# A change to a kernel

A Trainium2 kernel in raw Bass. Each change is traced through the code before it is run; then its result is given, and at the end why.

## The inputs

From the reference program:

~~~python
D_MODEL = 1024
BATCH = 1
SEQ = 256
DEPTH = 2
HEAD_DIM = 64
N_HEAD_SLOTS = D_MODEL // HEAD_DIM
MIX_WIDTH = N_HEAD_SLOTS * HEAD_DIM
HEADS_PER_MIXER = N_HEAD_SLOTS // 2
KV_HEADS = 2
GROUP = HEADS_PER_MIXER // KV_HEADS
HQ = HEADS_PER_MIXER * HEAD_DIM
KVW = KV_HEADS * HEAD_DIM
Q_BLOCK = 128
NSA_CMP_LEN = 32
NSA_CMP_STRIDE = 16
NSA_SEL_LEN = 64
NSA_SEL_TOP = 8
NSA_WINDOW = 512
NSA_FORCE = 1e4
SWA_WINDOW = 128
MOBA_BLOCK = 256
MOBA_TOP = 3
MOBA_Q_CHUNK = 32
REL_BUCKETS = 32
REL_MAX_DIST = 128
D_FF = ((8 * D_MODEL // 3 + 255) // 256) * 256
RMS_EPS = 1e-6
NEG = -1e30
AB_WIDTH = HQ + 6 * KVW + 3 * HEADS_PER_MIXER + HQ + 2 * KVW
CD_WIDTH = HQ + 2 * KVW + 3 * HQ
N_EVEN = (DEPTH + 1) // 2
N_ODD = DEPTH // 2
DEPTH_2 = 1
MIX_WIDTH_2 = D_MODEL
ATTN_WIDTH = MIX_WIDTH_2 // 2
N_Q_HEADS = ATTN_WIDTH // HEAD_DIM
N_KV_HEADS = 2
KV_WIDTH = N_KV_HEADS * HEAD_DIM
TOK_WIDTH = MIX_WIDTH_2 - ATTN_WIDTH
N_TOK_HEADS = TOK_WIDTH // HEAD_DIM
CHUNK = 128
def setup_inputs(seed=0):
    out = dict(first_inputs(seed))
    for name, value in second_inputs(seed + 1).items():
        if name != "x":
            out[name + "_2"] = value
    return out
def setup_inputs(seed=0):
    import zlib
    import numpy as np
    out = dict(_drawn_inputs(seed))
    spreads = {}
    factors = {'swa_sinks': 8.0,
     'b_ada_2': 5.744,
     'g_norm1_2': 5.083,
     'g_q_2': 8.0,
     'g_k_2': 8.0,
     'g_tok_v_2': 8.0,
     'b_s_2': 8.0,
     'g_attn_out_2': 7.397,
     'g_tok_out_2': 7.247,
     'g_norm2_2': 5.274,
     'b_conv_2': 8.0}
    for name, (base, spread) in spreads.items():
        noise = np.random.default_rng([zlib.crc32(name.encode()), seed]).standard_normal(out[name].shape)
        drawn = base * np.exp(spread * noise) if base else spread * noise
        out[name] = __import__('jax').numpy.asarray(drawn.astype(out[name].dtype))
    for name, factor in factors.items():
        out[name] = (out[name] * factor).astype(out[name].dtype)
    return out
~~~

## The kernel

This version passes the check below. Parts that the changes do not touch are left out, as marked.

~~~python
import math
from contextlib import ExitStack
import numpy as np
import concourse.bass as bass
from concourse import mybir
F32 = mybir.dt.float32
F32R = mybir.dt.float32r
ALU = mybir.AluOpType
ACT = mybir.ActivationFunctionType
AX = mybir.AxisListType.X
P = 128
D = 1024
KT = D // P
S = 256
QT = S // P
HD = 64
H = 8
G = 2
FF = 2816
FT = FF // P
REL = 32
NCMP, CLEN, CSTR = 15, 32, 16
EPS = 1e-6
BIG = 1e30
UW = 1024
COPIES = 16
# ... lines 27 to 33 left out
for _name, _n in (("ab", AB_UNITS), ("f0", FFN_UNITS), ("cd", CD_UNITS), ("f1", FFN_UNITS),
                  ("sb", SB_UNITS), ("f2", FFN_UNITS)):
    BASE[_name] = _p
    _p += _n
# ... lines 38 to 60 stand in the diff
JOBS = [job for n, job in enumerate(MODS) if n not in ON_TENSOR]
JOBS_END = {"start": len(JOBS)}
for _name, _parts in (("ab", ((1, SCALE), (1, SHIFT), (0, GATE))),
# ... lines 64 to 70 left out
    JOBS_END[_name] = len(JOBS)
JOBS_DONE = {(m, j // KT): d + 1 for d, (m, j) in enumerate(JOBS)}
def rel_bucket(dist):
    n = np.maximum(dist, 0)
    nf = np.maximum(n, 1).astype(np.float32)
    large = 16 + (np.log(nf / np.float32(16)) / np.float32(math.log(8.0)) * np.float32(16)).astype(np.int32)
    return np.where(n < 16, n, np.minimum(large, 31))
def shape_constants():
    c = np.zeros((P, CONST_COLS), np.float32)
    def put(name, a):
        at, n = CONST[name]
        a = np.asarray(a, np.float32).reshape(a.shape[0], -1)
        assert a.shape[1] == n, name
        c[:a.shape[0], at:at + n] = a
# ... lines 85 to 103 left out
    put("sin", np.sin(ang))
    tri = np.where(i[:, None] < i[None, :], 0.0, -BIG)
    put("stickmask", np.concatenate([tri, np.zeros((P, P)), tri], 1))
    q = np.arange(S)
# ... lines 108 to 114 stand in the diff
        for m in range(NCMP):
# ... lines 116 to 131 stand in the diff
    def inc(self, ins):
        ins.then_inc(self.sem, 1)
# ... lines 134 to 143 left out
def build_program(nc, A):
    with ExitStack() as ctx:
        def sb(name, shape, dt=F32):
            return ctx.enter_context(nc.sbuf_tensor(name, shape, dt))
        def sem(name):
            return ctx.enter_context(nc.semaphore(name))
# ... lines 150 to 156 left out
        crow = sb("crow", [P, 2, D])
        proj = sb("proj", [P, 13, S])
# ... lines 159 to 167 stand in the diff
        sn = sb("sn", [P, 2, 512])
        pr = sb("pr", [P, 2, 512])
        pt = sb("pt", [P, 2, 512])
        sq = sb("sq", [P, 2, 512])
        lnms = sb("lnms", [P, S])
        rstd = sb("rstd", [P, S])
# ... lines 174 to 177 left out
        con = sb("con", [P, CONST_COLS])
        par = sb("par", [P, PARAM_COLS])
# ... lines 180 to 198 left out
        bank = [ctx.enter_context(nc.psum_tensor(f"bank{i}", [P, 512], F32)) for i in range(8)]
        def const(name, rows=P):
            at, n = CONST[name]
            return con[0:rows, at:at + n]
        def param(name, rows=P):
# ... lines 204 to 210 stand in the diff
        cvec = param("c")
# ... lines 212 to 224 stand in the diff
        unit_used = [sem(f"unit_used{i}") for i in range(3)]
# ... lines 226 to 228 left out
        mod_used = sem("mod_used")
        c_landed = sem("c_landed")
        shift_psum = sem("shift_psum")
        kc_zero = sem("kc_zero")
        cw_landed = sem("cw_landed")
        table_half = sem("table_half")
        table_out = sem("table_out")
        strips_landed = sem("strips_landed")
        wst_landed = sem("wst_landed")
        misc_psum = sem("misc_psum")
        misc_taken = sem("misc_taken")
# ... lines 240 to 242 left out
        rstd_ready = sem("rstd_ready")
# ... lines 244 to 247 left out
        crow_psum = sem("crow_psum")
        crow_ready = sem("crow_ready")
# ... lines 250 to 253 left out
        h_ready = sem("h_ready")
# ... lines 255 to 330 left out
        out_ready = sem("out_ready")
# ... lines 332 to 338 stand in the diff
        SCALED0 = {"cd": 0, "sb": 18}
# ... lines 340 to 342 left out
        AB_NUMBER = {e: n for n, e in enumerate(AB_PROJ)}
# ... lines 344 to 350 stand in the diff
            t, tiles = (s // 2, ((5, 2, 0), (5, 3, 1))[s % 2]) if s < 8 else (s - 8, (9, 4, 2))
# ... lines 352 to 371 left out
        cs = lnms[:, :]
# ... lines 373 to 431 left out
        start_slots += [modbuf[:, 0, :], proj_flat[:, 0:D], proj_flat[:, D:2 * D], strips_flat[:, D:2 * D],
# ... lines 433 to 439 stand in the diff
                return 16 * ((d - JOBS_END["start"]) // 2 + 1)
            return 16 * ((d - JOBS_END["ab"]) // 4 + 1)
        def job_buffer(d):
            if d < JOBS_END["start"]:
# ... lines 444 to 472 left out
        def bcast(ap, shape):
            return ap.broadcast_to(shape)
# ... lines 475 to 482 left out
        def _(sp):
# ... lines 484 to 493 left out
            def load_job(d):
# ... lines 495 to 498 left out
                else:
                    sp.wait_ge(unit_used[d - JOBS_END["start"]], 1)
                dst, landed, _ = job_buffer(d)
                sp.dma_start(dst, A["mods"][d + len(ON_TENSOR)]).then_inc(landed, 16)
            def load_start_job(q):
                if 11 <= q < 15:
                    sp.wait_ge(mod_used, q - 8)
                sp.dma_start(start_slots[q], A["mods"][q]).then_inc(start_full[q], 16)
            def load_start_unit(e):
                sp.dma_start(start_units[e], A["weights"][e]).then_inc(unit_full[e], 16)
            class Cursor:
                job = JOBS_END["start"]
            def jobs_upto(n):
# ... lines 512 to 551 stand in the diff
                                 A["cmp_w"][1][:, n * CLEN // 2:(n + 1) * CLEN // 2]).then_inc(cw_landed, 16)
            for p in range(12, 14):
                load_unit(p)
            for s in range(AB_STEPS):
                if s == 6:
                    sp.dma_start(con[:, CONST_FIRST:], A["consts"][:, CONST_FIRST:]).then_inc(con_landed, 16)
                for e in AB_FILL[s]:
# ... lines 559 to 584 left out
            for e in range(4, SB_UNITS):
                load_unit(BASE["sb"] + e + RING)
                jobs_upto(JOBS_END["f1"] + min(KT, 2 * e // 3))
                if e == 4:
                    sp.dma_start(wst, A["w_s"]).then_inc(wst_landed, 16)
            ffn("f2")
            for b in range(4):
                sp.wait_ge(out_ready, b + 1)
                sp.dma_start(A["out"][:, 2 * b:2 * b + 2, :], tt[:, 2 * b:2 * b + 2, :]).then_inc(out_stored, 16)
            sp.wait_ge(out_stored, 64)
        @block.gpsimd
        def _(pool):
# ... lines 597 to 608 stand in the diff
            chain = Count(act_done)
            def link(ins):
                chain.inc(ins)
                act.wait_ge(chain.sem, chain.now())
# ... lines 613 to 615 left out
            def split_high(p, i=None):
# ... lines 617 to 625 left out
                nc.scalar.activation(wH[:, slot, :], raw[:, slot, :], ACT.Copy).then_inc(hi_ready[c], 1)
            def split_upto(n):
                while hi.at < min(n, N_UNITS):
                    split_high(hi.at)
                    hi.at += 1
            def norm_rstd(n):
                act.wait_ge(sq_used, 4 * n + 4)
                link(nc.scalar.activation(lnms[:, :], bank[6][:, 0:S], ACT.Ln, bias=epst[:, 0:1], scale=1.0 / D))
                nc.scalar.activation(rstd[:, :], lnms[:, :], ACT.Exp, scale=-0.5).then_inc(rstd_ready, 1)
            def squares(n, ready, src):
                if n > 0:
# ... lines 637 to 647 stand in the diff
                squares(n, lambda b: act.wait_ge(x_landed[b // 2], 16) if a == 0 else act.wait_ge(x_ready, KT * (a - 1) + 2 * b + 2),
                        lambda b: xfl[:, b * 512:(b + 1) * 512])
                norm_rstd(n)
            def first_row(k):
                act.wait_ge(xr_ready, k // 2 + 1)
                act.wait_ge(mod_used, ON_VECTOR.index(2 * k) + 1)
                if 2 * k + 1 in ON_TENSOR:
                    act.wait_ge(shift_psum, ON_TENSOR.index(2 * k + 1) + 1)
                    link(nc.scalar.activation(mv[:, 0, k:k + 1], bank[6][:, S:S + 1], ACT.Identity,
                                              bias=modb[:, 0, k:k + 1]))
                else:
                    act.wait_ge(mod_used, ON_VECTOR.index(2 * k + 1) + 1)
# ... lines 660 to 716 left out
            def ffn(phase, norm, a):
# ... lines 718 to 773 left out
                if phase == "f0":
                    act.wait_ge(c_landed, 32)
                    nc.scalar.activation(crow[:, 1, :], crow[:, 1, :], ACT.Silu).then_inc(csil_ready, 1)
                nc.scalar.preload_act_table_set("natural_log_exp_and_others")
# ... lines 778 to 786 stand in the diff
                nc.scalar.activation(pt[:, n, :], bank[(2, 7)[n]][:, :],
                                     ACT.Copy).then_inc(misc_taken if n else table_half, 1)
            first_high(0)
# ... lines 790 to 798 stand in the diff
                src, dst = ab_neg_tile(b), ab_prob_tile(b)
# ... lines 800 to 806 left out
                if b >= 16:
                    h = ab_head(b)
                    nc.scalar.activation(sinkx[:, h, :], nm[:, b, :], ACT.Exp,
                                         bias=param("sinks")[:, h:h + 1]).then_inc(sink_exp, 1)
            def ab_weigh(s):
                act.wait_ge(weights_ready, s + 1)
                for b in (2 * s, 2 * s + 1):
                    p = ab_prob_tile(b)[:, 0:P]
                    nc.scalar.activation(p, p, ACT.Copy, scale=sm[:, b, 0:1]).then_inc(weighed_first, 1)
            def ab_take_pt(b):
# ... lines 817 to 819 left out
                nc.scalar.activation(pt[:, b % 2, 0:384], ab_turn_bank(b)[:, 0:384], ACT.Copy).then_inc(pt_ready, 1)
            def ab_features_high(f):
# ... lines 822 to 825 left out
                dst = aH[:, f, :] if f < 4 else hH[:, f - 4, 0:S]
                nc.scalar.activation(dst, ab_o_bank(f)[:, 0:S], ACT.Copy).then_inc(fT_high, 1)
# ... lines 828 to 834 stand in the diff
            nc.scalar.activation(gwH[:, :, :].rearrange("p k n -> p (k n)"), param("wga"),
                                 ACT.Copy).then_inc(gw_ready, 1)
            ab_take(2)
            for q in range(QT):
                if q == 0:
                    act.wait_ge(v_psum, 1)
                else:
# ... lines 842 to 853 stand in the diff
                    ab_take_pt(2 * s - 4)
# ... lines 855 to 858 left out
                if s == 5:
                    act.wait_ge(pcT_psum, 1)
                    nc.scalar.activation(pcT, bank[3][:, 0:S].rearrange("p (q n) -> p q n", q=QT),
                                         ACT.Copy).then_inc(pcT_ready, 1)
# ... lines 863 to 885 left out
            def stick_log(h):
                act.wait_ge(zabs_ready, h + 1)
                link(nc.scalar.activation(stick_sp[h % 2], stick_sp[h % 2], ACT.Exp, scale=-1.0))
                nc.scalar.activation(stick_sp[h % 2], stick_sp[h % 2], ACT.Ln,
                                     bias=ones[:, 0:1]).then_inc(zlog_ready, 1)
# ... lines 891 to 920 left out
                nc.scalar.activation(tt[:, n % 2, :], unit_tile("sb", e), ACT.Square,
                                     bias=ucol[:, e % 2:e % 2 + 1]).then_inc(qk_sq, 1)
                finish_unit("sb", e, unit_tile("sb", e))
# ... lines 924 to 959 left out
                finish_unit("sb", e, unit_tile("sb", e), ACT.Gelu_apprx_tanh)
# ... lines 961 to 968 left out
            finish_unit("sb", 10, unit_tile("sb", 10))
# ... lines 970 to 1025 left out
        def _(dve):
            chain = Count(dve_done)
            def link(ins):
                chain.inc(ins)
                dve.wait_ge(chain.sem, chain.now())
# ... lines 1031 to 1041 left out
            def split_upto(n):
                while lo.at < min(n, N_UNITS):
                    split_low(lo.at)
                    lo.at += 1
# ... lines 1046 to 1066 left out
            def take(name):
                dve.wait_ge(misc_psum, misc[name] + 1)
            def taken(ins):
                ins.then_inc(misc_taken, 1)
# ... lines 1071 to 1087 left out
            def add_pair(n, b):
                buf = squares_buffer(n, b)
                dve.wait_ge(sq_ready, 4 * n + b + 1)
                V.tensor_tensor(buf[:, 0:S], buf[:, 0:S], buf[:, S:2 * S], ALU.add).then_inc(pair_ready, 1)
# ... lines 1092 to 1123 left out
            def take_unit(phase, e, scale=1.0):
# ... lines 1125 to 1131 left out
                if scale == 1.0:
                    ins = V.tensor_tensor(dst, src, rstd[:, :], ALU.mult)
                else:
                    ins = V.scalar_tensor_tensor(out=dst, in0=src, scalar=scale, in1=rstd[:, :], op0=ALU.mult, op1=ALU.mult)
# ... lines 1136 to 1164 left out
            def take_o(j, a0, col, signal=None):
                dve.wait_ge(pv_done, a0 + H)
                for q in range(QT):
                    dst = otok[:, q, col:col + 512].rearrange("p (h d) -> p h d", d=HD)
                    src = bank[2 * (j % 2) + q][:, :].rearrange("p (h d) -> p h d", d=HD)
                    ins = V.tensor_tensor(dst, src, bcast(rg[:, :, q:q + 1], [P, H, HD]), ALU.mult)
# ... lines 1171 to 1179 left out
            def ffn(phase, m):
# ... lines 1181 to 1185 left out
                def step(t):
# ... lines 1187 to 1201 left out
                    else:
# ... lines 1203 to 1210 left out
                        for n in range(2):
                            z = sq[:, t % 2, n * S:(n + 1) * S]
                            dst = pr[:, t % 2, n * S:(n + 1) * S]
# ... lines 1214 to 1217 left out
                        for n in range(2):
                            z = sq[:, t % 2, n * S:(n + 1) * S]
                            dst = pr[:, t % 2, n * S:(n + 1) * S]
                            ins = V.scalar_tensor_tensor(out=dst[:, 0:S - 1], in0=z[:, 1:S],
# ... lines 1222 to 1241 left out
                    step(t)
# ... lines 1243 to 1248 stand in the diff
            V.scalar_tensor_tensor(out=sc1[:, 0:4, :], in0=modb[:, 0:4, KT:2 * KT], scalar=1.0, in1=nw[:, :, 0],
                                   op0=ALU.add, op1=ALU.mult)
# ... lines 1251 to 1255 left out
            def first_norm(b):
                V.tensor_tensor(tt[:, 2 * b:2 * b + 2, :], x[:, 2 * b:2 * b + 2, :],
                                bcast(rstd[:, :].unsqueeze(1), [P, 2, S]), ALU.mult).then_inc(xr_ready, 1)
            def first_low(k):
# ... lines 1260 to 1267 stand in the diff
            jobs_upto(2)
# ... lines 1269 to 1275 left out
            jobs_upto(JOBS_END["start"])
            for k in range(2, 6):
                first_low(k)
# ... lines 1279 to 1290 stand in the diff
            split_upto(8)
            take("gates")
            taken(V.tensor_copy(gates_f, bank[7][0:24, 0:S]))
            split_upto(9)
            def compressed_input(e, n):
                dve.wait_ge(proj_done, e + 1)
                base_ap = proj[:, e, :]
                win = bass.AP(base_ap.tensor, base_ap.offset, [list(base_ap.ap[0]), [1, CLEN], [CSTR, NCMP]])
                V.tensor_tensor(pt[:, n, :].rearrange("p (l n) -> p l n", n=16)[:, :, 0:NCMP], win,
                                bcast(param("pe").unsqueeze(2), [P, CLEN, NCMP]), ALU.add).then_inc(kpe_ready, 1)
            def ab_neg(b):
                h, dst = ab_head(b), ab_neg_tile(b)
# ... lines 1303 to 1306 left out
                bk = ab_score_bank(b)
# ... lines 1308 to 1311 left out
            def ab_weigh(s):
                t, sums = ab_heads(s)[0], sm[:, 2 * s:2 * s + 2, :]
                if s < 8:
                    dve.wait_ge(prob_ready, 2 * s + 2)
                    link(V.reciprocal(sums, sums))
                    gates = gt[:, :, :].rearrange("p q (g t j) -> p t j g q", g=G, j=3)[:, t, 1 + s % 2]
                    ins = V.tensor_tensor(sums, sums, gates, ALU.mult)
# ... lines 1319 to 1331 left out
                V.tensor_tensor(low, ab_o_bank(f)[:, 0:S], high.bitcast(F32), ALU.subtract).then_inc(fT_ready, 1)
# ... lines 1333 to 1344 stand in the diff
                    ab_weigh(s - 1)
# ... lines 1346 to 1348 left out
                        ab_features_low(f)
# ... lines 1350 to 1355 stand in the diff
                    link(V.tensor_copy(kc[0:HD, 0, 0:NCMP], bank[7][0:HD, 0:NCMP]))
                    taken(V.tensor_copy(kc[HD:P, 1, 0:NCMP], bank[6][HD:P, 0:NCMP]))
# ... lines 1358 to 1362 left out
                if s == 2:
                    take("vrep")
                    rep = bank[7][:, 0:P].rearrange("p (g d) -> p g d", g=G)
                    for t in range(4):
                        hm = bcast(const("headmask").rearrange("p (g t) -> p t g", g=G)[:, t].unsqueeze(2), [P, G, HD])
                        ins = V.tensor_tensor(vcb(t).rearrange("p (g d) -> p g d", g=G), rep, hm, ALU.mult)
# ... lines 1369 to 1378 stand in the diff
                    s3 = cs.rearrange("p (r n) -> p r n", n=16)
                    link(V.tensor_reduce(cm[:, 0, :], s3, AX, ALU.min))
                    V.tensor_tensor(s3, s3, bcast(cm[:, 0, :].unsqueeze(2), [P, 16, 16]),
# ... lines 1382 to 1412 left out
            for e in range(18):
# ... lines 1414 to 1420 stand in the diff
                take_unit("cd", e, CD_SCALE[e])
                split_upto(base + e + 6)
# ... lines 1423 to 1522 left out
            link(V.tensor_scalar(qgain[:, 0:1], param("gqk")[:, 0:1], 0.125, None, ALU.mult))
# ... lines 1524 to 1529 left out
                        link(V.tensor_scalar(out, src, param("gqk")[:, 1:2], None, ALU.mult))
# ... lines 1531 to 1577 left out
            for q in range(QT):
                ins = V.tensor_tensor(otok[:, q, 0:512].rearrange("p (h d) -> p h d", d=HD),
# ... lines 1580 to 1612 left out
        def _(pe):
# ... lines 1614 to 1621 left out
            def misc_free(name):
                if misc[name] > 0:
                    pe.wait_ge(misc_taken, misc[name])
            def sum_square(n, b):
                if b == 0 and n >= 1:
                    pe.wait_ge(rstd_ready, n)
# ... lines 1628 to 1634 stand in the diff
                mm(bank[6][:, 0:S], ones, buf[:, 0:S], start=(b == 0), stop=False, skip_group_check=True)
                mm(bank[6][:, 0:S], ones, buf[:, S:2 * S], start=False, stop=(b == 3),
# ... lines 1637 to 1652 left out
            def first_pair(p0, outs, a, width):
# ... lines 1654 to 1657 left out
                for k in range(KT):
                    pe.wait_ge(h_ready, KT * a + k + 1)
                    for e in range(2):
                        cols = slice(k * P, (k + 1) * P)
# ... lines 1662 to 1739 left out
            def keep_clock(bk, n):
                for _ in range(n):
                    mm(bk[:, 384:512], ident, ones, start=True, stop=True, skip_group_check=True)
# ... lines 1743 to 1788 left out
            def scores(a, h, qtile, ktile):
                r = slice((h // 4) * HD, (h // 4 + 1) * HD)
                q, k = proj[r, qtile + h % 4, :], proj[r, ktile, :]
                bk = bank[4 + slot_of(a)]
# ... lines 1793 to 1802 left out
            def first_columns(e, k):
                if k == 0:
                    pe.wait_ge(unit_full[e], 16)
                pe.wait_ge(row_ready, k + 1)
                last = mm(proj_bank("ab", e)[:, 0:S], start_units[e][:, k * P:(k + 1) * P], tt[:, k, :],
                          start=(k == 0), stop=(k == KT - 1), skip_group_check=True)
                if k == KT - 1:
                    last.then_inc(unit_used[e], 1)
            def first_values(k):
                if k == 0:
                    for e in range(3, 6):
                        pe.wait_ge(unit_full[e], 16)
                cols = slice(k * P, (k + 1) * P)
                for q in range(QT):
                    out = bank[q][:, 0:384].rearrange("p (c n) -> p c n", c=3)
                    row = tt[:, k, q * P:(q + 1) * P]
                    if q == 0 or k < KT - 1:
                        last = mm(out, row, start_values[:, :, cols], start=(k == 0), stop=(k == KT - 1),
                                  skip_group_check=True)
                        if k == KT - 1:
                            last.then_inc(v_psum, 1)
                    else:
                        for c in range(3):
# ... lines 1826 to 1860 stand in the diff
                first_values(k)
            def compress(name, n):
                pe.wait_ge(cw_landed, 32 if n == 0 else 96)
                pe.wait_ge(kpe_ready, n + 1)
                misc_free(name)
                win = pt[:, n, :].rearrange("p (l n) -> p l n", n=16)
                for l in range(CLEN):
                    for g in range(G):
# ... lines 1869 to 1877 left out
                last.then_inc(misc_psum, 1)
# ... lines 1879 to 1892 left out
            def ab_scores(s):
                t, qt, kt, _ = ab_heads(s)
# ... lines 1895 to 1917 left out
            def ab_pv(s):
                t, _, _, vcol = ab_heads(s)
# ... lines 1920 to 1927 left out
                cols = [slice(i * HD, (i + 1) * HD) for i in range(2)]
# ... lines 1929 to 1940 left out
            def ab_out(e):
# ... lines 1942 to 1949 left out
                for m in range(KT):
                    last = three(bank[2 + m // 2][:, (m % 2) * S:(m % 2 + 1) * S], wH[:, slot, m * P:(m + 1) * P],
                                 wL[:, slot, m * P:(m + 1) * P], high, low, kt == 0 and m % 2 == 0, kt == 7)
# ... lines 1953 to 1978 stand in the diff
                if s == 3:
                    misc_free("cscore")
# ... lines 1981 to 1987 left out
                    last.then_inc(misc_psum, 1)
# ... lines 1989 to 2025 left out
            def stick_z(h):
                r = slice((h % 2) * HD, (h % 2 + 1) * HD)
                q, k = proj[r, 5 + h // 2, :], proj[r, 9 + h // 2, :]
                bk = bank[5]
                if h >= 1:
                    pe.wait_ge(zabs_ready, h)
# ... lines 2032 to 2038 stand in the diff
                    pe.wait_ge(proj_done, PROJ0["cd"] + 15)
# ... lines 2040 to 2062 left out
            def stick_suffix(h):
# ... lines 2064 to 2066 left out
                bk, w = bank[7], stick_sp[h % 2]
# ... lines 2068 to 2226 left out
def kernel(**inputs):
# ... lines 2228 to 2250 left out
    wga = w[:, cuts["ga"]:cuts["ga"] + 24]
# ... lines 2252 to 2278 left out
    params = np.zeros((P, PARAM_COLS), np.float32)
    def put(name, v, rows=P, at=0):
        c0 = PARAM[name][0] + at
        params[:rows, c0:c0 + v.shape[1]] = v
# ... lines 2283 to 2290 left out
    put("gout", tiles(a["g_attn_out_2"][0]))
    put("gout", tiles(a["g_tok_out_2"][0]), at=4)
    put("gqk", np.tile(a["g_q_2"][0], 2)[:, None])
    put("gqk", np.tile(a["g_k_2"][0], 2)[:, None], at=1)
    put("gtokv", np.tile(a["g_tok_v_2"], (P, 1)))
    put("sinks", np.tile(a["swa_sinks"], (P, 1)))
    put("pe", np.tile(a["nsa_cmp_pe"][0].T, (2, 1)))
    put("wga", wga.reshape(KT, P, 24).transpose(1, 0, 2).reshape(P, -1))
    cw = np.concatenate([a["w_conv_2"][0], a["b_conv_2"]], 0)
    cw = cw.reshape(4, 2, FT, P).transpose(3, 2, 1, 0)
# ... lines 2301 to 2326 stand in the diff
                                                a["nsa_cmp_wv"][0].transpose(1, 0, 2)])),
# ... lines 2328 to 2330 left out
    aps = {n: nc.dram_tensor(f"in_{n}", v.shape, F32, kind="ExternalInput").ap() for n, v in arrays.items()}
    aps["table"] = nc.dram_tensor("bias_table", (P, 1024), F32, kind="Internal").ap()
    aps["out"] = nc.dram_tensor("out_dram", (P, KT, S), F32, kind="ExternalOutput").ap()
# ... lines 2334 to 2337 left out
~~~

## The check

Each version is built for the chip and then run in the instruction-level simulator with its race detector on. The run must end, and the outputs must be finite and agree with the reference within bounds. A version can fail by a data race, a semaphore race, a deadlock, NaN or inf, wrong values, a read of memory that it has not written, or a refusal by the build. The simulator fills memory that was never written with NaN and refuses most reads of bytes that still belong to an earlier tile. The race detector takes semaphore waits and drains, with what follows from them, as order. Queue order serves between TensorE's matmuls and transposes, except in the row-tile case below; on another engine it does not order a compute instruction's write after an earlier compute instruction's read, whatever the distance. It also counts as data races, when nothing orders them, two engines on one PSUM bank and 32-partition quadrant, reads included; two matmuls from different row tiles of one tiling mode into one bank and quadrant; and two Pool instructions in which different Q7 cores both read or both write the same 16 partitions, the cores being counted from each operand's start partition. A wait on an engine's compute instruction covers its earlier compute instructions. Most reads of SBUF or PSUM bytes last written under another tensor's name are refused, padding included.

## Change 1, to the kernel above

~~~diff
--- before.py
+++ after.py
@@ -38,23 +38,22 @@
 N_UNITS = _p
 CONST = {}
 _c = 0
-for _name, _n in (("ident", P), ("ones", P), ("cmpmask", QT * 16), ("rowvalid", QT), ("select", P), ("headmask", H),
+for _name, _n in (("ident", P), ("ones", P), ("rowvalid", QT), ("select", P), ("headmask", H),
                   ("blockones", P), ("rot", P), ("tri", P), ("neg1", P), ("cos", S), ("sin", S),
                   ("stickmask", 3 * P)):
     CONST[_name] = (_c, _n)
     _c += _n
 CONST_COLS = _c
-CONST_START = CONST["cmpmask"][0]
 CONST_FIRST = CONST["blockones"][0]
 PARAM = {}
 _c = 0
 for _name, _n in (("c", KT), ("modb", 6 * 24), ("normw", 11 * KT), ("sinks", H),
-                  ("relblock", 32), ("wga", KT * 24), ("pe", CLEN), ("gout", 8), ("gqk", 2),
+                  ("wga", KT * 24), ("pe", CLEN), ("gout", 8), ("gqk", 2),
                   ("gtokv", HD), ("conv", FT * 8), ("bs", 4 * P)):
     PARAM[_name] = (_c, _n)
     _c += _n
 PARAM_COLS = _c
-PARAM_FIRST = PARAM["relblock"][0]
+PARAM_FIRST = PARAM["wga"][0]
 SHIFT, SCALE, GATE = range(3)
 MODS = [(0, part * KT + k) for k in range(KT) for part in (SCALE, SHIFT)]
 ON_TENSOR = [2 * KT - 1]
@@ -108,7 +107,6 @@
     n = np.arange(16)
     dist = q[:, None] - (CSTR * n + CLEN - 1)[None]
     ok = (dist >= 0) & (n < NCMP)[None]
-    put("cmpmask", np.where(ok, 0.0, BIG).reshape(QT, P, 16).transpose(1, 0, 2))
     put("rowvalid", ok.any(1).astype(np.float32).reshape(QT, P).T)
     sel = np.zeros((NCMP, P), np.float32)
     for h in range(H):
@@ -116,16 +114,12 @@
             sel[m, h * 16 + m] = 1.0
     put("select", sel)
     put("headmask", (i[:, None] // 16 == np.arange(H)[None]).astype(np.float32))
-    hot = np.zeros((4, REL, 4, S), np.float32)
-    for m in range(NCMP):
-        hot[m % 4, rel_bucket(dist[:, m]), m // 4, q] = 1.0
-    hot_cmp = hot.reshape(P, 4 * S)
     far = 255 - np.arange(512)
-    rel = np.zeros((REL + 2, 768), np.float32)
+    rel = np.zeros((REL + 2, 512), np.float32)
     rel[rel_bucket(far), np.arange(512)] = -1.0
-    rel[REL, 0:512] = far < 0
-    rel[REL + 1, 0:512] = far >= 128
-    return c, hot_cmp, rel
+    rel[REL] = far < 0
+    rel[REL + 1] = far >= 128
+    return c, rel
 class Count:
     def __init__(self, sem):
         self.sem, self.n, self.i, self.per = sem, 0, None, 0
@@ -159,9 +153,8 @@
         cw_values = [t.rearrange("p (l e) -> p l e", e=HD)
                      for t in (proj[:, 9:13, :].rearrange("p a s -> p (a s)"), modbuf[:, 3, :])]
         vt = sb("vt", [P, QT, 5, P])
-        strips = sb("strips", [P, 8, S, 2])
-        wst = strips[:, 0:2, :, :].rearrange("p a s j -> p (a s j)").rearrange("p (h c) -> p h c", h=H)
-        bc = sb("bc", [P, QT, 16, H])
+        strips = sb("strips", [P, 4, S, 4])
+        wst = strips[:, 0, :, :].rearrange("p s j -> p (s j)").rearrange("p (h c) -> p h c", h=H)
         otok = sb("otok", [P, QT, D])
         tt = otok[:, :, :].rearrange("p q (k s) -> p (q k) s", s=S)
         cw = otok[:, :, :].rearrange("p q n -> p (q n)").rearrange("p (l e) -> p l e", e=HD)
@@ -204,7 +197,7 @@
             at, n = PARAM[name]
             return par[0:rows, at:at + n]
         def strip(n, cols=slice(0, S)):
-            return strips[:, n // 2, cols, n % 2]
+            return strips[:, n // 4, cols, n % 4]
         ident, ones = const("ident"), const("ones")
         normw = param("normw").rearrange("p (n k) -> p n k", k=KT)
         modb = param("modb").rearrange("p (m j) -> p m j", j=24)
@@ -212,13 +205,12 @@
         conv = param("conv").rearrange("p (t c) -> p t c", c=8)
         xfl = x[:, :, :].rearrange("p k s -> p (k s)")
         ttf = tt.rearrange("p k s -> p (k s)")
-        rel = strips[0:REL + 2, 0:2, :, :].rearrange("p a s j -> p (a s j)")[:, 0:768]
-        hot_cmp = proj[:, 9:13, :].rearrange("p a s -> p (a s)")
+        rel = strips[0:2 * (REL + 2), 0, :, :].rearrange("p s j -> p (s j)")[:, 0:S + 4 * P]
         par_landed = sem("par_landed")
         con_landed = sem("con_landed")
         x_landed = [sem(f"x_landed{i}") for i in range(2)]
         rel_landed = sem("rel_landed")
-        hot_landed = sem("hot_landed")
+        cs_ready = sem("cs_ready")
         raw_full = [sem(f"raw_full{i}") for i in range(RING)]
         hi_ready = [sem(f"hi_ready{i}") for i in range(3)]
         lo_ready = [sem(f"lo_ready{i}") for i in range(3)]
@@ -332,7 +324,7 @@
         out_stored = sem("out_stored")
         PAIRED = [0, 1, 3, 5, 7, 10]
         NORMS = ["A0", "B0", "A1", "B1", "A2", "B2", "A3", "B3", "A4", "A5", "A6"]
-        MISC = ["table", "bc", "gates", "gatesT", "cmpk", "cmpv", "vrep", "cscore"]
+        MISC = ["table", "gates", "gatesT", "cmpk", "cmpv", "vrep", "cscore"]
         misc = {name: i for i, name in enumerate(MISC)}
         PROJ0 = {"ab": 0, "cd": 13, "sb": 31}
         NPROJ = {"ab": 13, "cd": 18, "sb": 14}
@@ -344,7 +336,7 @@
         AB_STEPS = 15
         AB_FILL = [[8], [9], [10], [], [11], [12], [13], [14], [15], [16], [17], [18], [19, 20], [21, 22], [23]]
         def ab_split(s):
-            return min(29, max(e for fill in AB_FILL[:s + 1] for e in fill) + 5)
+            return min(29, 10 + 2 * s, max(e for fill in AB_FILL[:s + 1] for e in fill) + 5)
         def ab_jobs(s):
             return min(JOBS_END["ab"], JOBS_END["start"] + (24 * (s + 1) + 13) // 14)
         def ab_heads(s):
@@ -433,7 +425,7 @@
                         strips_flat[:, 2 * D:3 * D], raw[:, 2, :], raw[:, 3, :], raw[:, 4, :], raw[:, 5, :],
                         strips_flat[:, 3 * D:4 * D]]
         raw_freed = [1, 2, 12, 13, 14, 15]
-        warm = rstd[:, 0:P]
+        warm = con[:, CONST_FIRST:CONST_FIRST + P]
         ON_VECTOR = [n for n in range(2 * KT) if n not in ON_TENSOR]
         def job_value(d):
             if d < JOBS_END["ab"]:
@@ -512,40 +504,36 @@
                 while Cursor.job < n:
                     load_job(Cursor.job)
                     Cursor.job += 1
-            sp.dma_start(par[:, 0:PARAM_FIRST], A["params"][:, 0:PARAM_FIRST]).then_inc(par_landed, 16)
             sp.dma_start(crow[0:1, 1, :], A["c"][0:1, :]).then_inc(c_landed, 16)
-            sp.dma_start(con[:, 0:CONST_START], A["consts"][:, 0:CONST_START]).then_inc(con_landed, 16)
-            sp.dma_start(rel, A["rel"]).then_inc(rel_landed, 16)
             for half in range(2):
                 ks = slice(half * KT // 2, (half + 1) * KT // 2)
                 sp.dma_start(x[:, ks, :], A["xT"][:, ks, :]).then_inc(x_landed[half], 16)
+            sp.dma_start(par[:, 0:PARAM_FIRST], A["params"][:, 0:PARAM_FIRST]).then_inc(par_landed, 16)
+            sp.dma_start(rel, A["rel"]).then_inc(rel_landed, 16)
             load_start_job(0)
+            load_start_job(1)
             load_start_unit(0)
-            load_start_job(1)
             load_start_unit(1)
+            load_start_job(2)
+            load_start_job(3)
             load_start_job(15)
-            load_start_job(2)
-            load_start_unit(2)
-            load_start_job(3)
-            for e in range(3, 6):
+            for e in range(2, 6):
                 load_start_unit(e)
             for q in range(4, 15):
                 load_start_job(q)
             load_unit(6)
-            sp.dma_start(hot_cmp, A["hot_cmp"]).then_inc(hot_landed, 16)
             sp.dma_start(par[:, PARAM_FIRST:], A["params"][:, PARAM_FIRST:]).then_inc(par_landed, 16)
-            sp.dma_start(con[:, CONST_START:CONST_FIRST], A["consts"][:, CONST_START:CONST_FIRST]).then_inc(con_landed, 16)
+            sp.dma_start(con[:, 0:CONST_FIRST], A["consts"][:, 0:CONST_FIRST]).then_inc(con_landed, 16)
             load_unit(7)
             load_unit(8)
             load_unit(9)
+            sp.wait_ge(h_ready, KT)
             sp.wait_ge(unit_used[2], 2)
-            sp.wait_ge(h_ready, KT)
             for g in range(G):
                 sp.dma_start(cw[g * HD:(g + 1) * HD], A["cmp_w"][0]).then_inc(cw_landed, 16)
             for p in range(10, 12):
                 load_unit(p)
             jobs_upto(JOBS_END["start"] + 2)
-            sp.wait_ge(misc_psum, misc["bc"] + 1)
             for n in range(2):
                 for g in range(G):
                     sp.dma_start(cw_values[n][g * HD:(g + 1) * HD],
@@ -597,12 +585,14 @@
             nc.gpsimd.memset(warm, 1.0).then_inc(warm_ready, 1)
             nc.gpsimd.memset(kc[:, :, :], 0.0).then_inc(kc_zero, 1)
             nc.gpsimd.memset(epst[:, :], EPS).then_inc(eps_ready, 1)
+            pool.wait_ge(rstd_ready, 1)
+            nc.gpsimd.memset(cs, BIG).then_inc(cs_ready, 1)
             pool.wait_ge(table_out, 16)
-            pool.wait_ge(mod_used, JOBS_END["start"])
+            pool.wait_ge(mod_used, 11)
             pool.wait_ge(shift_psum, 1)
             for a in (0, 4, 1, 5, 2, 6, 3, 7):
-                diag = bass.AP(A["table"].tensor, 2 * (P - 1 - a),
-                               [[8 * 1024 - 2 * 8, COPIES], [1024, 8], [1, 2 * S]])
+                diag = bass.AP(A["table"].tensor, 4 * (P - 1 - a),
+                               [[8 * 1024 - 4 * 8, COPIES], [2048, 4], [1, 4 * S]])
                 pool.dma_start(strips[a:P:8].rearrange("p a s j -> p a (s j)"), diag).then_inc(strips_landed, 16)
         @block.scalar
         def _(act):
@@ -637,11 +627,6 @@
                     act.wait_ge(sq_used, 4 * n)
                 for b in range(4):
                     ready(b)
-                    if n == 0 and b % 2 == 1:
-                        half = b // 2
-                        act.wait_ge(crow_psum, half + 1)
-                        nc.scalar.activation(crow[:, 0, half * 512:(half + 1) * 512], bank[(3, 5)[half]][:, :],
-                                             ACT.Copy).then_inc(crow_ready, 1)
                     nc.scalar.activation(squares_buffer(n, b), src(b), ACT.Square).then_inc(sq_ready, 1)
             def norm_a(a):
                 n = NORMS.index(f"A{a}")
@@ -778,9 +763,9 @@
                 if norm is not None:
                     norm_b(norm, phase)
             nc.scalar.preload_act_table_set("natural_log_exp_and_others")
-            act.wait_ge(par_landed, 16)
             act.wait_ge(eps_ready, 1)
             norm_a(0)
+            act.wait_ge(par_landed, 16)
             first_row(0)
             act.wait_ge(misc_psum, misc["table"] + 1)
             for n in range(2):
@@ -790,9 +775,10 @@
             for k in range(1, 7):
                 first_row(k)
                 first_high(k)
-            act.wait_ge(table_half, 1)
-            act.wait_ge(misc_taken, misc["table"] + 1)
-            act.dma_start(A["table"], pt[:, :, :].rearrange("p a b -> p (a b)")).then_inc(table_out, 16)
+                if k == 4:
+                    act.wait_ge(table_half, 1)
+                    act.wait_ge(misc_taken, misc["table"] + 1)
+                    act.dma_start(A["table"], pt[:, :, :].rearrange("p a b -> p (a b)")).then_inc(table_out, 16)
             first_row(7)
             first_high(7)
             def ab_exp(b):
@@ -828,7 +814,7 @@
             def ab_take(e):
                 n = AB_NUMBER[e]
                 take_proj("ab", e, proj[:, AB_TILE[n], :], -0.125 if AB_TILE[n] >= 5 else 1.0)
-            split_upto(7)
+            split_upto(8)
             for e in range(2):
                 ab_take(e)
             act.wait_ge(par_landed, 32)
@@ -842,12 +828,10 @@
                     wait_unit(act, 5)
                 nc.scalar.activation(vt[:, q, 0:3, :], bank[q][:, 0:384].rearrange("p (c n) -> p c n", c=3),
                                      ACT.Copy).then_inc(vab_ready, 1)
-            split_upto(10)
             ab_take(6)
-            split_upto(11)
+            split_upto(9)
             act.wait_ge(misc_psum, misc["gatesT"] + 1)
             nc.scalar.activation(small[:, 0:48], bank[7][:, 0:48], ACT.Exp, scale=-1.0).then_inc(misc_taken, 1)
-            split_upto(12)
             ab_take(7)
             for s in range(AB_STEPS):
                 if 2 <= s <= 9:
@@ -1243,6 +1227,10 @@
                 lo.at = base + 3 * FT + 4
                 if phase != "f2":
                     split_upto(base + 3 * FT + 5)
+            for half in range(2):
+                dve.wait_ge(crow_psum, half + 1)
+                V.tensor_copy(crow[:, 0, half * 512:(half + 1) * 512], bank[(3, 5)[half]][:, :]).then_inc(crow_ready, 1)
+                add_pair(0, half)
             dve.wait_ge(par_landed, 16)
             link(V.tensor_scalar(nsink[:, :], param("sinks"), -1.0, None, ALU.mult))
             nw = normw[:, 0:8, :].rearrange("p (m n) k -> p m n k", n=2)
@@ -1260,8 +1248,8 @@
                 dve.wait_ge(hH_ready, k + 1)
                 V.tensor_tensor(hL[:, k, 0:S], tt[:, k, :], hH[:, k, 0:S].bitcast(F32),
                                 ALU.subtract).then_inc(h_ready, 1)
-            for b in range(4):
-                add_pair(0, b)
+            add_pair(0, 2)
+            add_pair(0, 3)
             jobs_upto(1)
             dve.wait_ge(rstd_ready, 1)
             first_norm(0)
@@ -1279,12 +1267,6 @@
             split_upto(7)
             first_low(6)
             first_low(7)
-            take("bc")
-            dve.wait_ge(con_landed, 32)
-            link(V.tensor_scalar(bc[:, :, :, :].rearrange("p q n h -> p (q n h)"), bank[2][:, 0:S], -1.0, None,
-                                 ALU.mult))
-            cmask = bcast(const("cmpmask").rearrange("p (q n) -> p q n", q=QT).unsqueeze(3), [P, QT, 16, H])
-            taken(V.tensor_tensor(bc[:, :, :, :], bc[:, :, :, :], cmask, ALU.add))
             dve.wait_ge(gw_ready, 1)
             V.tensor_tensor(gwL[:, :, :].rearrange("p k n -> p (k n)"), param("wga"),
                             gwH[:, :, :].rearrange("p k n -> p (k n)").bitcast(F32), ALU.subtract).then_inc(gw_ready, 1)
@@ -1333,12 +1315,10 @@
             dve.wait_ge(table_out, 16)
             dve.wait_ge(par_landed, 32)
             compressed_input(0, 0)
-            compressed_input(1, 1)
-            split_upto(11)
             dve.wait_ge(misc_taken, misc["gatesT"] + 1)
             link(V.tensor_scalar(small[:, 0:48], small[:, 0:48], 1.0, None, ALU.add))
             link(V.reciprocal(gt[:, :, :].rearrange("p q n -> p (q n)"), small[:, 0:48]))
-            split_upto(12)
+            dve.wait_ge(con_landed, 16)
             dve.wait_ge(strips_landed, 16 * (P // COPIES))
             for s in range(AB_STEPS):
                 if 1 <= s <= 12:
@@ -1350,6 +1330,8 @@
                 if s < 12:
                     ab_neg(2 * s)
                     ab_neg(2 * s + 1)
+                if s == 0:
+                    compressed_input(1, 1)
                 if s == 1:
                     take("cmpk")
                     dve.wait_ge(kc_zero, 1)
@@ -1369,10 +1351,13 @@
                     taken(ins)
                 if s == 3:
                     take("cscore")
+                    dve.wait_ge(cs_ready, 1)
                     for q in range(QT):
-                        dst = cs[:, q * P:(q + 1) * P].rearrange("p (g t n) -> p g t n", g=G, n=16)
-                        src = bank[7][:, q * P:(q + 1) * P].rearrange("p (t g n) -> p g t n", g=G, n=16)
-                        bias = bc[:, q].rearrange("p n (g t) -> p g t n", g=G)
+                        n = (7, NCMP)[q]
+                        dst = cs[:, q * P:(q + 1) * P].rearrange("p (g t n) -> p g t n", g=G, n=16)[:, :, :, 0:n]
+                        src = bank[7][:, q * P:(q + 1) * P].rearrange("p (t g n) -> p g t n", g=G, n=16)[:, :, :, 0:n]
+                        at = (1 - q) * P + CLEN - 1
+                        bias = strips[:, 0:G, at:S:CSTR, :].rearrange("p g n t -> p g t n")
                         ins = V.tensor_tensor(dst, src, bias, ALU.add)
                         taken(ins) if q == QT - 1 else link(ins)
                     dve.wait_ge(misc_taken, misc["cscore"] + 1)
@@ -1414,7 +1399,7 @@
                 if e == 16:
                     neg_scores(24, MOBA_ORDER[0])
                 if e == 17:
-                    dve.wait_ge(con_landed, 48)
+                    dve.wait_ge(con_landed, 32)
                     stick_in(0)
                     values(VALUES["cd"][16])
                     break
@@ -1628,7 +1613,7 @@
                 buf = squares_buffer(n, b)
                 if n in PAIRED:
                     pe.wait_ge(pair_ready, 4 * PAIRED.index(n) + b + 1)
-                    mm(bank[6][:, 0:S], ones, buf[:, 0:S], start=(b == 0), stop=(b == 3),
+                    mm(bank[6][:, 0:S], warm if n == 0 else ones, buf[:, 0:S], start=(b == 0), stop=(b == 3),
                        skip_group_check=True).then_inc(sq_used, 1)
                     return
                 pe.wait_ge(sq_ready, 4 * n + b + 1)
@@ -1826,35 +1811,37 @@
                             mm(out[:, c], row, start_values[:, c, cols], start=False, stop=True,
                                skip_group_check=True).then_inc(unit_used[c], 1)
             pe.wait_ge(warm_ready, 1)
-            for _ in range(5):
-                mm(bank[0][:, 384:512], warm, warm, start=True, stop=True, skip_group_check=True)
-            pe.wait_ge(con_landed, 16)
+            def keep_warm(bk, n):
+                for _ in range(n):
+                    mm(bk[:, 384:512], warm, warm, start=True, stop=True, skip_group_check=True)
+            keep_warm(bank[0], 5)
             pe.wait_ge(c_landed, 16)
             for half in range(2):
-                mm(bank[(3, 5)[half]][:, :], const("ones", 1), crow[0:1, 1, half * 512:(half + 1) * 512], start=True, stop=True,
+                mm(bank[(3, 5)[half]][:, :], warm[0:1, :], crow[0:1, 1, half * 512:(half + 1) * 512], start=True, stop=True,
                    skip_group_check=True).then_inc(crow_psum, 1)
             norm_sums("A0")
             pe.wait_ge(rel_landed, 16)
             for half in range(2):
-                out = bank[(2, 7)[half]][:, :].rearrange("p (n j) -> p n j", j=2)
-                for j in range(2):
-                    last = mm(out[:, :, j], rel[:, 512 + j * P:512 + (j + 1) * P], rel[:, half * S:(half + 1) * S], start=True, stop=True,
+                out = bank[(2, 7)[half]][:, :].rearrange("p (n j) -> p n j", j=4)
+                for j in range(4):
+                    last = mm(out[:, :, j], rel[:, S + j * P:S + (j + 1) * P], rel[:, half * P:(half + 1) * P], start=True, stop=True,
                               skip_group_check=True)
             last.then_inc(misc_psum, 1)
-            keep_clock(bank[0], 2)
+            keep_warm(bank[0], 4)
             pe.wait_ge(par_landed, 16)
             for e in range(2):
                 first_columns(e, 0)
+            keep_warm(bank[0], 4)
             pe.wait_ge(rstd_ready, 1)
             shift_product(15)
-            first_columns(2, 0)
-            keep_clock(bank[0], 3)
-            for e in range(3):
+            for e in range(2):
                 first_columns(e, 1)
-            first_values(0)
-            first_values(1)
-            misc_free("bc")
-            keep_clock(bank[2], 6)
+            for k in range(2):
+                first_columns(2, k)
+            for k in range(2):
+                first_values(k)
+            misc_free("gates")
+            keep_warm(bank[2], 3)
             for k in range(2, KT):
                 for e in range(3):
                     first_columns(e, k)
@@ -1953,26 +1940,19 @@
                     if kt == 7 and m in (1, 3, 5):
                         last.then_inc(y_ready, 1)
                 last.then_inc(unit_used[e % 3], 1)
-            pe.wait_ge(hot_landed, 16)
-            pe.wait_ge(par_landed, 32)
-            hot = hot_cmp.rearrange("p (g q) -> p g q", g=4)
-            for q in range(QT):
-                for g in range(4):
-                    last = mm(bank[2][:, q * P + g * 32:q * P + (g + 1) * 32], hot[:, g, q * P:(q + 1) * P],
-                              param("relblock"), start=True, stop=True, skip_group_check=True)
-            last.then_inc(misc_psum, 1)
             ab_project(6)
+            misc_free("gates")
             pe.wait_ge(gw_ready, 2)
             for k in range(KT):
                 last = three(bank[7][0:24, 0:S], gwH[:, k], gwL[:, k], hH[:, k, 0:S], hL[:, k, 0:S], k == 0, k == KT - 1)
             last.then_inc(misc_psum, 1)
             ab_project(7)
             misc_free("gatesT")
+            pe.wait_ge(con_landed, 16)
             for q in range(QT):
                 last = nc.tensor.transpose(bank[7][:, q * 24:(q + 1) * 24], gates_f[:, q * P:(q + 1) * P],
                                            const("ident", 24)[:, 0:24])
             last.then_inc(misc_psum, 1)
-            pe.wait_ge(con_landed, 32)
             for s in range(AB_STEPS):
                 if s < 12:
                     ab_scores(s)
@@ -2032,7 +2012,7 @@
                 mm(bk[:, 0:S], k[:, 0:P], q, start=True, stop=True, skip_group_check=True)
                 mm(bk[:, S:3 * P], k[:, P:S], q[:, P:S], start=True, stop=True,
                    skip_group_check=True).then_inc(z_psum, 1)
-            pe.wait_ge(con_landed, 48)
+            pe.wait_ge(con_landed, 32)
             base = BASE["cd"]
             for e in range(18):
                 if e == 16:
@@ -2301,26 +2281,25 @@
     put("conv", cw.reshape(P, -1))
     bs = a["b_s_2"][0].reshape(4, 2, P)
     put("bs", np.repeat(bs.transpose(1, 0, 2), HD, 0).reshape(P, -1))
-    blk = np.zeros((4, REL, 4, H), np.float32)
-    for n in range(4):
-        blk[n, :, n, :] = a["rel_table"][:, :H]
-    put("relblock", blk.reshape(P, 32))
     matrices = [*a["mod_w"].reshape(4, D, MW), a["w_ada_2"][0][:, 0:MW], a["w_ada_2"][0][:, MW:]]
     mods = np.zeros((len(MODS), P, D), np.float32)
     for n, (m, j) in enumerate(MODS):
         cols = matrices[m][:, j * P:(j + 1) * P]
         mods[n] = cols.reshape(KT, P, P).transpose(1, 0, 2).reshape(P, D) if n in ON_TENSOR else cols.T
-    consts, hot_cmp, rel = shape_constants()
+    consts, far = shape_constants()
     heads_of = np.concatenate([a["rel_table"], np.full((1, 16), BIG, np.float32),
-                               np.repeat(np.float32([[0.0, BIG]]), 8, 1)], 0).reshape(REL + 2, 8, 2)
-    rel[:, 512:] = np.tile(heads_of.transpose(0, 2, 1)[:, :, None, :], (1, 1, COPIES, 1)).reshape(REL + 2, 2 * P)
+                               np.repeat(np.float32([[0.0, BIG]]), 8, 1)], 0).reshape(REL + 2, 4, 4)
+    rel = np.zeros((2, REL + 2, S + 4 * P), np.float32)
+    for n in range(2):
+        rel[n, :, 0:S] = far[:, n * S:(n + 1) * S]
+        rel[n, :, S:].reshape(REL + 2, 4, COPIES, 4, 2)[:, :, :, :, n] = heads_of.transpose(0, 2, 1)[:, :, None, :]
+    rel = rel.reshape(2 * (REL + 2), S + 4 * P)
     arrays = {
         "weights": units,
         "mods": mods,
         "c": np.stack([a["c"][0], a["c_2"][0]]),
         "params": params,
         "consts": consts,
-        "hot_cmp": hot_cmp,
         "rel": rel,
         "xT": np.ascontiguousarray(a["x"][0].T.reshape(KT, P, S).transpose(1, 0, 2)),
         "cmp_w": np.ascontiguousarray(np.stack([a["nsa_cmp_wk"][0].transpose(1, 0, 2),
~~~

### Trace

1. Hunks in order.
- Constants: `cmpmask`, `relblock` and `CONST_START` go; `PARAM_FIRST` becomes the start of `wga`; `rel` source is 512 wide; `hot_cmp` goes.
- SBUF: `strips` becomes [P, 4, S, 4]; `bc` goes; `wst`, `strip()` and `rel` are re-cut; `hot_landed` is replaced by `cs_ready`.
- `MISC` loses "bc"; `ab_split` gains `10 + 2 * s`; `warm` moves from `rstd` to the `blockones` columns of `con`.
- SP: x before par, con in two pieces instead of three, no wait on "bc" before the `cw_values` loads.
- Pool: memset of `cs`; `mod_used` wait 11; new table pattern.
- ACT: no crow copy; table store after k == 4; fewer early splits.
- DVE: crow copies and two `add_pair` first; bc block gone; `compressed_input(1, 1)` inside s == 0; cscore bias from strips.
- PE: `warm` replaces `ones`/`ident` early; table in 4 columns; hot matmuls gone; con waits renumbered.
- Host: `rel` packed as 68 rows by 768.

2. `rel` contents. Row block n holds `far[:, n*S:(n+1)*S]` in columns 0:256, and heads in 512 columns viewed as (4 j, 16 copies, 4 a, 2 n). That reshape splits only the last axis of a strided slice, so it is a view and the assignment sticks. `heads_of.transpose(0, 2, 1)` is (34, j, a), matching. Output row m = 8·copy + 2a + n, and K = 68 rows; rows of the other n contribute zero. Each half gives 128 positions × 4 j = 512 floats, one bank.

3. Does the diagonal read fit? Table address is copy·8192 + a·2048 + 4·(256n + pos) + j. `diag` starts at 4(127 − a0), steps 8192 − 32 per 8 partitions, then [2048, 4] and [1, 1024]. The last float used inside an a row is 508 + 1023 = 1531, below 2048. Thus strips[p, a, s, j] holds far index 127 − p + s, distance 128 + p − s. Head 4a + j agrees with `strip(n)`.

4. cscore bias. For q = 1, `at` = 31: 31, 47, …, 255 is 15 entries = `NCMP`. For q = 0, `at` = 159: 159, …, 255 is 7. Distance is 128 + p − (128(1−q) + 31 + 16n) = 128q + p − 31 − 16n, the wanted one. With q = 0, n = 7 the key lies at 143, above row 127, so all omitted entries are masked and keep BIG. `strips[:, 0:G]` is heads 0 to 7. Each operand has three free dims, equal shapes [2, 4, n]; only one tensor is in PSUM. All-masked rows subtract a minimum near 1e30, finite, and `rowvalid` exists for them.

5. Who writes `cs` first? `cs` is `lnms`. ACT's Ln writes it and Exp reads it before `rstd_ready` rises; Pool waits `rstd_ready` 1, then `memset(cs, BIG)` raises `cs_ready`; DVE waits it before s == 3 writes. The later `norm_rstd` belongs to a later norm. Closed.

6. `warm` in `con`. Pool writes it, PE waits `warm_ready`. Con's first DMA covers 0:`CONST_FIRST`, disjoint. The second DMA overwrites `blockones` at SP's s == 6. SP has by then passed `wait_ge(unit_used[2], 2)`, whose second increment comes from the last `first_values(7)`, behind every printed `keep_warm`. Closed. The name stays `con`, so no foreign-name read arises.

7. Are `ones`/`ident` read before they land? Norm 0 is in `PAIRED` and now uses `warm`; crow broadcast uses `warm[0:1, :]`; `keep_clock` calls became `keep_warm`. The first `ident` use, the gate transposes, follows `con_landed` 16. DVE waits 16 before `headmask`; the second part is waited for at 32. The body of `shift_product` is left out.

8. Crow. ACT's copies become DVE's with the same `crow_ready` increments. PE writes banks 3 and 5, raises `crow_psum`, DVE reads. May `first_columns` overwrite those banks? It waits `row_ready` 1, which follows `first_row(0)` on ACT, which waits `mod_used` from a DVE job behind the copies. Ordered. `add_pair(0, 0)` waits `sq_ready` 1, and ACT's squares no longer wait on PE, so no cycle. The four pairs still run in order 0, 1, 2, 3.

9. Misc counts. table 0, gates 1, gatesT 2. PE `misc_free("gates")` needs `misc_taken` 1, ACT's copy of bank 7, whose completion covers the earlier bank 2 copy; `keep_warm(bank[2], 3)` and the bank 7 gate sums are safe. Gates takes to 2, PE waits 2; ACT's exp makes 3, DVE waits 3. Matches.

10. Strips reuse. `start_slots` counted from the end: 15 is strips 3D:4D, 14 to 11 raw, 10 and 9 the other strips blocks. `mod_used` 11 covers jobs 0 to 10; `shift_psum` covers 15; `table_out` follows PE's reading of `rel`. All four strips blocks are accounted for.

11. SP without the "bc" wait. `cw_values[0]` is proj 9:13, no longer holding `hot_cmp`, and start jobs use proj 0:8. `cw_values[1]` is `modbuf[:, 3]`, which PE's `first_values` reads; SP's wait for `unit_used[2]` 2 comes after the last of them, `first_values(7)`. `cw` over `tt` still waits both `h_ready` and `unit_used[2]`. One question: PE's `cw_landed` 32 shares a semaphore with four value DMAs. The Trainium skill's DMA page warns that two in flight can fill one count. The removed wait was on PE's `misc_psum`, which never implied key landing, so the change adds no missing order of landing; it does let the value DMAs be issued sooner. This stays a small open risk.

12. Split deadlock? ACT `split_upto(8)` handles units 6 and 7; their `raw` slots free when DVE ends jobs 0 and 1, which wait on neither. DVE's 8 follows. DVE 9 needs ACT 9, after `ab_take(6)`, which needs only units through 6. PE's `ab_project(7)` has unit 7. In the steps, `ab_split` gives 10, 12, 14, then 15, 16; fills need 9, 10, 11 for units 8, 9, 10. Enough, and never above the former bound, so no new slot demand.

13. `compressed_input(1, 1)` at DVE s == 0 needs `proj_done` 2, and PE runs `ab_scores(0)` straight on entering the loop, so `ab_neg(0)` and `ab_neg(1)` proceed. PE's compress calls are in left-out lines after the scores; DVE reaches `take("cmpk")` only at s == 1, after both inputs. `pt` is rewritten only after `table_out`.

14. Table store at k == 4: waits `table_half` 1 and `misc_taken` 1, both ACT's own earlier copies. Nothing there waits for k ≥ 5. `par` order: `relblock` had the only PE need of par 32; ACT still waits 32 for `wga`.

15. Weighing. No certain fault appears. The riskiest new access is the cscore bias with `cs` prefilled by Pool; it is closed by `dve.wait_ge(cs_ready, 1)` and the earlier `strips_landed` wait. Residual doubt lies in the shared `cw_landed` and left-out bodies. The forecast is a pass.

Verdict before the run: it passes the check (chance of passing: 80 in 100).

### Result

The version failed with a semaphore race.

~~~text
SemaphoreRace: PE (I-5377) waits for semaphore $147 cw_landed >= 32, which can be met by SP (I-95) (incremented it to 16), SP (I-96) (incremented it to 32) and also by SP (I-107) (incremented it to 80), SP (I-108) (incremented it to 96): on hardware the wait may pass after either.
~~~

## Trying a fix

Step 11 found this: PE's wait for 32 means the two key loads, I-95 and I-96 (16, 32). Nothing printed holds value loads I-107 and I-108 (80, 96) behind them. SP must see 32 before issuing any value load.

~~~diff
--- before.py
+++ after.py
@@ -535,4 +535,5 @@
                 load_unit(p)
             jobs_upto(JOBS_END["start"] + 2)
+            sp.wait_ge(cw_landed, 32)
             for n in range(2):
                 for g in range(G):
~~~

All four value increments then follow both key increments, so none can stand in for a key load at PE's wait; the wait for 96 still counts all six. SP waits only for loads it has already issued, so no cycle arises, and no count or space changes. The main risk is a second fault hidden by the first, perhaps in `strips`, `warm` or `cs`, or in left-out lines. Chance of passing: 80 in 100.

The patched version passed the check.

The pass confirms that the added `sp.wait_ge(cw_landed, 32)` closes the race and exposes no further failure in this check; the patched version was not run on a chip. It cures the fault: SP issues the value loads only once both key loads have landed. It gives up the overlap of the key loads with the value loads, and also holds back SP's later loads. The change otherwise stays whole.

## Why change 1 failed

A DMA increment that can meet a wait in place of one that the wait counted has to be ordered after that wait or after the increments it counted; the Trainium skill's DMA page warns that a later DMA's engine completions can fill an earlier count. The old "bc" wait gave neither order in the printed lines, and why the earlier version passed cannot be read from them. A chip could be harmed, since PE could read `cw` bytes that have not landed (not run).

The trace in hindsight. Step 11 reached the right place and dropped it. It argued that the removed wait "never implied key landing, so the change adds no missing order of landing", and called the rest "a small open risk". That tested only whether the old wait was a proof, not whether the new program has one. Step 15 then forecast a pass with the question still open.

The printed code and the message settle it. Between the key loads and the value loads SP has only `load_unit` calls and `jobs_upto(JOBS_END["start"] + 2)`, and no printed line of these waits on `cw_landed` or on PE's compress. The body of `load_unit` is left out, but the message shows that no such order came from it. Step 11 also noted that the value loads can now be issued sooner. The patched version puts the missing order at that spot.

To carry over. When a change removes a wait in front of DMAs that share a semaphore with earlier DMAs, list every increment of that semaphore. A wait for less than the total that the later DMAs could meet in place of the earlier ones needs an order that keeps the later DMAs unissued until the wait has passed or the earlier ones have landed, or the later DMAs need a semaphore of their own.
